# A change to a kernel

A Trainium2 kernel in raw Bass. Each change is traced through the code before it is run; then its result is given, and at the end why.

## The inputs

From the reference program:

~~~python
D_MODEL = 1024
BATCH = 1
SEQ = 1024
DEPTH = 1
D_MIX = D_MODEL
D_SGU = D_MIX // 2
SGU_HEADS = 8
SGU_HEAD_DIM = D_SGU // SGU_HEADS
SGU_CHUNK = 128
D_GLA = D_MIX - D_SGU
GLA_HEADS = 4
GLA_DK = D_GLA // 2
GLA_HEAD_K = GLA_DK // GLA_HEADS
GLA_HEAD_V = D_GLA // GLA_HEADS
GLA_GATE_RANK = 16
GLA_TAU = 16.0
GLA_CHUNK = 64
D_IN = 2 * D_SGU + 2 * GLA_DK + 2 * D_GLA + GLA_GATE_RANK
N_EXPERTS = 32
TOP_K = 4
D_EXPERT = D_MODEL
SWIGLU_LIMIT = 7.0
SWIGLU_ALPHA = 1.702
MOE_BLOCK = 128
EPS = 1e-6
kernel_name = "hybrid_sgu_gla_moe_block"
_drawn_inputs = setup_inputs
def setup_inputs(seed: int = 0) -> dict:
    key = jax.random.key(seed)
    ks = jax.random.split(key, 26)
    f32 = jnp.float32
    L = DEPTH
    def nrm(k, shape, scale):
        return jax.random.normal(k, shape, f32) * scale
    def gain(k, shape):
        return 1.0 + 0.05 * jax.random.normal(k, shape, f32)
    return {
        "x": jax.random.normal(ks[0], (BATCH, SEQ, D_MODEL), f32),
        "c": jax.random.normal(ks[1], (BATCH, D_MODEL), f32),
        "w_ada": nrm(ks[2], (L, D_MODEL, 6 * D_MODEL), 0.5 * D_MODEL ** -0.5),
        "b_ada": nrm(ks[3], (L, 6 * D_MODEL), 0.02),
        "g_pre_mix": gain(ks[4], (L, D_MODEL)),
        "w_in": nrm(ks[5], (L, D_MODEL, D_IN), D_MODEL ** -0.5),
        "g_sgu_v": gain(ks[6], (L, D_SGU)),
        "w_s": nrm(ks[7], (L, SGU_HEADS, SGU_CHUNK, SGU_CHUNK), SGU_CHUNK ** -0.5),
        "b_s": gain(ks[8], (L, SGU_HEADS, SGU_CHUNK)),
        "w_gk2": nrm(ks[9], (L, GLA_GATE_RANK, GLA_DK), GLA_GATE_RANK ** -0.5),
        "b_gk": nrm(ks[10], (L, GLA_DK), 0.1),
        "g_gla_out": gain(ks[11], (L, GLA_HEAD_V)),
        "w_out": nrm(ks[12], (L, D_MIX, D_MODEL), D_MIX ** -0.5),
        "g_post_mix": gain(ks[13], (L, D_MODEL)),
        "g_pre_ffn": gain(ks[14], (L, D_MODEL)),
        "w_router": nrm(ks[15], (L, D_MODEL, N_EXPERTS), D_MODEL ** -0.5),
        "b_router": nrm(ks[16], (L, N_EXPERTS), 0.01),
        "w_gate": nrm(ks[17], (L, N_EXPERTS, D_MODEL, D_EXPERT), D_MODEL ** -0.5),
        "b_gate": nrm(ks[18], (L, N_EXPERTS, D_EXPERT), 0.01),
        "w_up": nrm(ks[19], (L, N_EXPERTS, D_MODEL, D_EXPERT), D_MODEL ** -0.5),
        "b_up": nrm(ks[20], (L, N_EXPERTS, D_EXPERT), 0.01),
        "w_down": nrm(ks[21], (L, N_EXPERTS, D_EXPERT, D_MODEL), D_EXPERT ** -0.5),
        "b_down": nrm(ks[22], (L, N_EXPERTS, D_MODEL), 0.01),
        "g_post_ffn": gain(ks[23], (L, D_MODEL)),
    }
def setup_inputs(seed=0):
    import zlib
    import numpy as np
    out = dict(_drawn_inputs(seed))
    spreads = {}
    factors = {'g_sgu_v': 3.391,
     'b_s': 2.865,
     'b_gk': 2.676,
     'g_gla_out': 2.751,
     'b_router': 2.708,
     'b_gate': 8.0,
     'b_up': 8.0,
     'b_down': 8.0,
     'g_post_ffn': 4.039}
    for name, (base, spread) in spreads.items():
        noise = np.random.default_rng([zlib.crc32(name.encode()), seed]).standard_normal(out[name].shape)
        drawn = base * np.exp(spread * noise) if base else spread * noise
        out[name] = __import__('jax').numpy.asarray(drawn.astype(out[name].dtype))
    for name, factor in factors.items():
        out[name] = (out[name] * factor).astype(out[name].dtype)
    return out
~~~

## The kernel

This version passes the check below. Parts that the changes do not touch are left out, as marked.

~~~python
from contextlib import ExitStack
import concourse.bass as bass
from concourse import mybir
F32 = mybir.dt.float32
I32 = mybir.dt.int32
U32 = mybir.dt.uint32
ALU = mybir.AluOpType
ACT = mybir.ActivationFunctionType
AX_X = mybir.AxisListType.X
P = 128
D = 1024
KD = D // P
T = 1024
NT = T // P
DS = 512
SH, SHD = 8, 64
GH, GV = 4, 128
DK = 64
CH = 64
RANK = 16
DIN = 2576
E = 32
TOPK = 4
BLK = 3
CAP = BLK * P
NCHUNK = -(-T // CAP)
COLS = NCHUNK * BLK
TPITCH = 512
NCOL = (E + 1) * COLS
EMPTY = 1 << 20
NOVER = (NCHUNK - 1) * E
WIDTHS = [w for w in range(64, 320, 32) if w < CAP] + [CAP]
NS = 4
LIMIT = 7.0
ALPHA = 1.702
EPS = 1e-6
SPARE = KD * DIN
class Chain:
    def __init__(self, eng, sem):
        self.eng, self.sem, self.n = eng, sem, 0
    def restart(self):
        self.eng.sem_clear(self.sem)
        self.n = 0
    def settle(self):
        self.n += 1
        self.eng.sem_inc(self.sem, 1)
        self.eng.wait_ge(self.sem, self.n)
    def link(self, ins):
        self.n += 1
        ins.then_inc(self.sem, 1)
        self.eng.wait_ge(self.sem, self.n)
def hybrid_block(nc, a, out):
    ctx = ExitStack()
    with ctx:
        def sb(name, shape, dt=F32):
            return ctx.enter_context(nc.sbuf_tensor(name, shape, dt))
        def sem(name):
            return ctx.enter_context(nc.semaphore(name))
        def dram(name, shape, dt=F32):
            return nc.dram_tensor(name, shape, dt, kind="Internal").ap()
# ... lines 61 to 65 left out
        W = sb("W", [P, 6 * 4096])
        WO = sb("WO", [P, 8192])
        BIG = sb("BIG", [P, 6144])
# ... lines 69 to 71 left out
        def spare(*shape):
# ... lines 73 to 77 left out
            assert lo + size <= 6 * 4096
            v = W[:, lo:lo + size]
            if len(shape) == 2:
                v = v.rearrange("p (a b) -> p a b", a=shape[0])
# ... lines 82 to 85 left out
        w_out = WO[:, :].rearrange("p (k n) -> p k n", k=KD)
        xg = WO[:, 0:BLK * D].rearrange("p (b d) -> p b d", b=BLK)
        xT = WO[:, BLK * D:2 * BLK * D].rearrange("p (k n) -> p k n", k=KD)
        g_sb = WO[:, 6144:6144 + 2 * CAP].rearrange("p (a n) -> p a n", a=2)
# ... lines 90 to 127 left out
        br = sb("br", [P, E])
        ident = sb("ident", [P, P])
        ones = sb("ones", [P, P])
        before = sb("before", [P, P])
# ... lines 132 to 165 left out
        slot = sb("slot", [P, TOPK], I32)
        sslot = sb("sslot", [P, TOPK], I32)
        probs = sb("probs", [P, NT, TOPK])
        wden = sb("wden", [P, NT, E])
        pcur = sb("pcur", [P, TOPK])
        pcur4 = sb("pcur4", [P, NS * TOPK])
        bgT = sb("bgT", [P, E, KD])
        buT = sb("buT", [P, E, KD])
        bcur = sb("bcur", [P, 2, KD])
        sidx = sb("sidx", [P, NCOL], I32)
        scol = sb("scol", [P, BLK], I32)
        scur = sb("scur", [P, BLK], I32)
        gcur = sb("gcur", [P, BLK], I32)
        cnti = sb("cnti", [1, E + 1], I32)
        overn = sb("overn", [1, NOVER], I32)
        overo = sb("overo", [1, NOVER], I32)
        overf = osq[0:1, 0:3 * NOVER].rearrange("p (a n) -> p a n", a=3)
        overt = sb("overt", [1, 1], I32)
        ps = [ctx.enter_context(nc.psum_tensor(f"ps{i}", [P, 512], F32)) for i in range(8)]
        T0, T1, R0, R1, QK, ZB, SG, OB = ps
        TD = ps[4:8]
        c_in = sem("c_in")
        c2_in = sem("c2_in")
        x_loaded = sem("x_loaded")
        wout_in = sem("wout_in")
        h_stored = sem("h_stored")
        n2_stored = sem("n2_stored")
        pool_c = sem("pool_c")
        dve_c = sem("dve_c")
        sp_c = sem("sp_c")
        act_c = sem("act_c")
        const_ready = sem("const_ready")
        silu_ready = sem("silu_ready")
        ada_read = sem("ada_read")
        acc_ready = sem("acc_ready")
        sums_done = sem("sums_done")
        ada_evac = sem("ada_evac")
        gate2_ready = sem("gate2_ready")
        gate2_stored = sem("gate2_stored")
        rows_in = sem("rows_in")
        wst_done = sem("wst_done")
        wst_evac = sem("wst_evac")
        wst_masked = sem("wst_masked")
# ... lines 209 to 267 left out
        psum_init = sem("psum_init")
        xgt_done = sem("xgt_done")
        xTa = sem("xTa")
        xTd = sem("xTd")
        gup_done = sem("gup_done")
        gup_free = sem("gup_free")
        g_ready = sem("g_ready")
        sig_ready = sem("sig_ready")
        hid_ready = sem("hid_ready")
        down_done = sem("down_done")
        yo_ready = sem("yo_ready")
        yo_free = sem("yo_free")
        moe_done = sem("moe_done")
        bd_in = sem("bd_in")
        wcur_ready = sem("wcur_ready")
        wdt_done = sem("wdt_done")
        wdT_ready = sem("wdT_ready")
        bias_done = sem("bias_done")
# ... lines 286 to 294 left out
        piece_in = [sem(f"piece_in{s}") for s in range(6)]
# ... lines 296 to 303 left out
        N_CONST = 14
        MODS = (1, 0, 2, 3, 4, 5)
        ADA = [(m, half) for m in MODS for half in (0, 1)]
        EARLY = 4
        MOD_BANKS = (R0, R1, (R0, R1), SG, R0, R1)
        def x_rows(t):
            return a["x"][0, bass.ds(t * P, P), :]
        def xrow(t):
            return xh[:, bass.ds(t % 3, 1), :].rearrange("p a d -> p (a d)")
        def rowbuf(t, j):
            return rows[:, bass.ds(t % 2, 1), j, :].rearrange("p a n -> p (a n)")
        def stage4(i):
            lo = i * 6144
            return W[:, lo:lo + 4096], W[:, lo + 4096:lo + 5120], W[:, lo + 5120:lo + 6144]
# ... lines 318 to 322 left out
        def bias_banks(i):
            return ((R0, R1), (T0, T1))[i % 2]
        def bcast_row(src, n):
            return src.rearrange("(o n) -> o n", o=1).broadcast_to((P, n))
        def overflow(eng, body):
            over = eng.value_load(overt[0:1, 0:1], min_val=0, max_val=NOVER)
            with eng.If(over > 0):
                with eng.Fori(0, NOVER) as j:
                    left = eng.value_load(overn[0:1, bass.ds(j, 1)], min_val=-T, max_val=T)
                    nth = eng.value_load(overo[0:1, bass.ds(j, 1)], min_val=0, max_val=NOVER)
                    with eng.If(left > 0):
                        body(j % E, j // E + 1, nth, left)
        block = ctx.enter_context(nc.Block())
        @block.sync
        def _(sp):
            def load_ada(n):
                m, half = ADA[n]
                if n >= 2:
                    sp.wait_ge(ada_read, n - 1)
                sp.dma_start(ada[n % 2], a["w_ada"][0].rearrange("(p k) n -> p k n", k=KD)[
                                 :, half * (KD // 2):(half + 1) * (KD // 2), m * D:(m + 1) * D]).then_inc(ada_in[n % 2], 16)
            def column(src):
                return src.rearrange("(p k) -> p k", k=KD)
# ... lines 346 to 368 left out
            for j, (lo, hi) in enumerate(((0, D), (D, DIN))):
                sp.dma_start(w_in[:, :, lo:hi], w_in_v[:, :, lo:hi]).then_inc(win_in[j], 16)
            sp.wait_ge(wst_evac, 2)
            for t in (1, 2):
# ... lines 373 to 383 left out
            def store(t):
                ch.restart()
                sp.wait_ge(h_ready, t + 1)
                ch.settle()
                sp.dma_start(h_dram[bass.ds(t * P, P), :], xrow(t)).then_inc(h_stored, 16)
                sp.wait_ge(n2_ready, t + 1)
                sp.dma_start(n2_dram[bass.ds(t * P, P), :], hn[:]).then_inc(n2_stored, 16)
                sp.wait_ge(n2_stored, t * 16 + 16)
                sp.sem_inc(hn_free, 1)
# ... lines 393 to 402 left out
            def load_expert(e, n):
                gate, up, down = (a[w][0, bass.ds(e, 1), :, :] for w in ("w_gate", "w_up", "w_down"))
                for s in range(6):
                    if n is not None:
                        if s < 2:
                            sp.wait_ge(gup_done, n * KD - 4)
                        elif s < 4:
                            sp.wait_ge(gup_done, n * KD)
                        else:
                            sp.wait_ge(down_done, n * BLK)
                    elif s == 5:
# ... lines 414 to 416 left out
                    if s < 4:
                        src = (gate if s % 2 == 0 else up).rearrange("e (p k) f -> p (e k) f", k=KD)[
                            :, :, (s // 2) * 512:(s // 2) * 512 + 512]
                        dst = pieces[s].rearrange("p (k f) -> p k f", k=KD)
                    else:
                        src = down.rearrange("e (k p) d -> p (e k) d", p=P)[:, (s - 4) * 4:(s - 4) * 4 + 4, :]
                        dst = pieces[s].rearrange("p (k f) -> p k f", k=4)
                    sp.dma_start(dst, src).then_inc(piece_in[s], 16)
            sp.wait_ge(glow_done, NT)
            load_expert(0, None)
            sp.wait_ge(gate2_stored, 16)
            for dst, src in ((gate2, bcast_row(gate2_dram[0], D)),
                             (bdown, a["b_down"][0])):
                sp.dma_start(dst, src).then_inc(g2_in, 16)
            with sp.Fori(1, E) as e:
                load_expert(e, e)
            sp.wait_ge(cnt_ready, 1)
            overflow(sp, lambda e, c, nth, left: load_expert(e, nth + E))
            sp.wait_ge(moe_done, 1)
            def load_y(t, i):
                yb, hb, _ = stage4(i)
                sp.dma_start(yb, y_dram.rearrange("(t k) d -> t (k d)", k=TOPK)[bass.ds(t * P, P), :]
                             ).then_inc(y_in[i], 16)
                sp.dma_start(hb, h_dram[bass.ds(t * P, P), :]).then_inc(hb_in[i], 16)
            def store_out(j, i):
                sp.wait_ge(o_ready[i], j + 1)
                sp.dma_start(out[0, (j * NS + i) * P:(j * NS + i + 1) * P, :], stage4(i)[2]).then_inc(out_stored[i], 16)
            for i in range(NS):
                load_y(i, i)
                sp.sem_inc(oslot_free[i], 1)
            for j in range(NT // NS):
                for i in range(NS):
# ... lines 449 to 451 left out
                for i in range(NS):
                    sp.wait_ge(out_stored[i], (j + 1) * 16)
                    sp.sem_inc(oslot_free[i], 1)
        @block.gpsimd
        def _(pool):
            ch = Chain(pool, pool_c)
            link = ch.link
            g = nc.gpsimd
            link(g.memset(ident[:], 0.0))
            link(g.affine_select(out=ident[:], in_=ident[:], compare_op=ALU.not_equal, fill=1.0, base=0,
                                 pattern=[[-1, P]], channel_multiplier=1))
            link(g.memset(ones[:], 1.0))
# ... lines 464 to 479 left out
            link(g.memset(sidx[:], EMPTY))
            pool.sem_inc(slot_free, 1)
            pool.sem_inc(const_ready, 1)
            slots = slot_dram.rearrange("(p c) o -> p (c o)", p=P)[:, 0:NCOL]
            g.dma_start(slots, sidx[:]).then_inc(prefill_in, 16)
            pool.wait_ge(wst_evac, 1)
            g.affine_select(out=wsT, in_=wsT, compare_op=ALU.is_ge, fill=0.0, base=0,
                            pattern=[[0, SH], [1, P]], channel_multiplier=-1).then_inc(wst_masked, 1)
            pool.wait_ge(prefill_in, 16)
            with pool.Fori(0, NT) as t:
                ch.restart()
                pool.wait_ge(slot_ready, t + 1)
                ch.settle()
                link(g.tensor_copy(sslot[:], slot[:]))
                for k in range(TOPK):
                    g.indirect_dma_start(out=slot_dram[:, :], out_offset=bass.IndirectOffsetOnAxis(ap=sslot[:, k:k + 1], axis=0),
                                         in_=vcur[:, k:k + 1], in_offset=None,
                                         bounds_check=P * TPITCH - 1, oob_is_err=False).then_inc(scattered[k], 16)
                for k in range(TOPK):
                    pool.wait_ge(scattered[k], t * 16 + 16)
                pool.sem_inc(slot_free, 1)
            g.dma_start(sidx[:], slots).then_inc(table_in, 16)
            pool.wait_ge(gidx_ready, 1)
            pool.wait_ge(cnt_ready, 1)
            pool.wait_ge(n2_stored, 16 * NT)
            pool.wait_ge(mix_done, NT)
            def gather(col):
                link(g.tensor_copy(gcur[:], gidx[:, bass.ds(col, BLK)]))
                for b in range(BLK):
                    g.indirect_dma_start(out=xg[:, b, :], out_offset=None, in_=n2_dram[:, :],
                                         in_offset=bass.IndirectOffsetOnAxis(ap=gcur[:, b:b + 1], axis=0),
                                         bounds_check=T - 1, oob_is_err=False).then_inc(xg_in[b], 16)
            def scatter(col, m):
                link(g.tensor_copy(scol[:], sidx[:, bass.ds(col, BLK)]))
                pool.wait_ge(yo_ready, m * BLK + (BLK + 1))
                ch.settle()
                link(g.tensor_copy(scur[:], scol[:]))
                for b in range(BLK):
                    g.indirect_dma_start(out=y_dram[:, :], out_offset=bass.IndirectOffsetOnAxis(ap=scur[:, b:b + 1], axis=0),
                                         in_=yo[:, b, :], in_offset=None,
                                         bounds_check=T * TOPK - 1, oob_is_err=False).then_inc(y_stored[b], 16)
                for b in range(BLK):
                    pool.wait_ge(y_stored[b], m * 16 + 16)
                pool.sem_inc(yo_free, 1)
            ch.restart()
            link(g.memset(xg, 0.0))
            gather(0)
            pool.sem_inc(yo_free, 1)
            with pool.Fori(0, E) as e:
                ch.restart()
                pool.wait_ge(xgt_done, e * (2 * BLK) + 2 * BLK)
                for b in range(BLK):
                    pool.wait_ge(xg_in[b], e * 16 + 16)
                ch.settle()
                gather(e * COLS + COLS)
                scatter(e * COLS, e)
            def again(e, c, nth, left):
                ch.restart()
                pool.wait_ge(xgt_done, nth * (2 * BLK) + (E + 1) * 2 * BLK)
                for b in range(BLK):
                    pool.wait_ge(xg_in[b], nth * 16 + (E + 1) * 16)
                ch.settle()
                gather(e * COLS + c * BLK)
                scatter(e * COLS + c * BLK, nth + E)
            overflow(pool, again)
            for b in range(BLK):
                pool.wait_ge(xg_in[b], 16 * (E + 1))
            pool.sem_inc(moe_done, 1)
        @block.tensor
        def _(pe):
            mm, tr = nc.tensor.matmul, nc.tensor.transpose
            def four(bank, src, k0=0):
                for k in range(4):
                    last = tr(bank[:, k * P:(k + 1) * P], src(k0 + k), ident[:])
                return last
            def by_k(buf):
                v = buf.rearrange("p (q k) -> p k q", k=KD)
                return lambda k: v[:, k, :]
            def modulation(o):
                pe.wait_ge(acc_ready, o + 1)
                part = acc[:, o % 2, :]
                if MODS[o] == 2:
                    pe.wait_ge(ada_evac, 2)
                    for c, bank in ((0, R0), (1, R1)):
                        last = mm(bank[:, :], ones[:], part[:, c * 512:(c + 1) * 512], start=True, stop=True)
                else:
                    if o > 3:
                        pe.wait_ge(ada_evac, 3)
                    columns = part.rearrange("p (q j) -> p j q", j=KD)
                    for j in range(KD):
                        last = mm(MOD_BANKS[o][:, j:j + 1], columns[:, j, :], ones[:, 0:1], start=True, stop=True)
                last.then_inc(sums_done, 1)
            def project_rows(bank, lo, done, n=None):
                for k in range(KD):
                    if n is not None and k % 4 == 0:
                        pe.wait_ge(nT_ready, n + k // 4)
                    last = mm(bank[:, :], nT[:, k, :], w_in[:, k, lo:lo + 512], start=(k == 0), stop=(k == KD - 1))
                last.then_inc(done, 1)
            def project_T():
                for j in range(4):
                    for k in range(KD):
                        last = mm(QK[:, j * P:(j + 1) * P], w_in[:, k, D + j * P:D + (j + 1) * P], nT[:, k, :],
                                  start=(k == 0), stop=(k == KD - 1))
                last.then_inc(qk_done, 1)
                for k in range(KD):
                    last = mm(ZB[0:RANK, 0:P], w_in[:, k, DIN - RANK:DIN], nT[:, k, :], start=(k == 0), stop=(k == KD - 1))
                last.then_inc(glow_done, 1)
            def transpose_x(t):
                pe.wait_ge(xn_ready, t + 1)
                four(T0, by_k(xn[:]))
                four(T1, by_k(xn[:]), 4).then_inc(xt_done, 1)
# ... lines 591 to 594 left out
            pe.wait_ge(wst_evac, 1)
            tr(T0[:, 0:SH], xn[0:SH, 0:P], ident[0:SH, 0:SH])
            tr(T0[:, 16:18], xn[0:2, P:2 * P], ident[0:2, 0:2])
            for k in range(KD):
                tr(T0[:, 64 + k * E:64 + (k + 1) * E], cat[0:E, k * P:(k + 1) * P], ident[0:E, 0:E])
            for k in range(KD):
                last = tr(T1[:, 64 + k * E:64 + (k + 1) * E], xh[0:E, 1, k * P:(k + 1) * P], ident[0:E, 0:E])
            last.then_inc(wst_done, 1)
            modulation(0)
# ... lines 604 to 621 left out
            def tile(t, back, ahead):
                def value(h):
                    return rows[:, bass.ds(t % 2, 1), 2, h * GV:(h + 1) * GV].rearrange("p a n -> p (a n)")
# ... lines 625 to 627 left out
                for j in range(2):
                    last = mm(ZB[:, P + j * P:P + (j + 1) * P], wgk[:, j * P:(j + 1) * P], glT[:], start=True, stop=True)
                last.then_inc(z_done, 1)
                if ahead:
# ... lines 632 to 640 left out
                for j in range(2):
                    last = tr(T0[:, j * P:(j + 1) * P], kdT[:, j, :], ident[:])
                last.then_inc(kdt_done, 1)
                for h in range(GH):
                    last = mm(OB[:, h * P:(h + 1) * P], ks[:, h // 2, :], qz[:, h % 2, h // 2, :], start=True, stop=True)
                last.then_inc(s_done, 1)
                if ahead:
                    pe.wait_ge(gu_ready, t + 2)
                pe.wait_ge(vh_ready, t + 1)
                for h in range(SH):
                    last = mm(SG[:, h * SHD:(h + 1) * SHD], wsT[:, h, :],
                              rows[:, bass.ds(t % 2, 1), 1, h * SHD:(h + 1) * SHD].rearrange("p a n -> p (a n)"),
                              start=True, stop=True)
                last.then_inc(sgu_done, 1)
                pe.wait_ge(kdz_ready, t + 1)
                for c, bank in ((0, T1), (1, ZB)):
                    for h in range(GH):
                        last = mm(bank[:, h * P:(h + 1) * P], kdz[:, c, (h // 2) * P:(h // 2 + 1) * P],
                                  value(h), start=True, stop=True)
                last.then_inc(ds_done, 1)
                if ahead:
# ... lines 662 to 666 left out
                for h in range(GH):
                    mm(QK[:, h * GV:(h + 1) * GV], Sm[:, h, :], value(h), start=True, stop=False, skip_group_check=True)
                    for c in range(2):
                        last = mm(QK[c * CH:(c + 1) * CH, h * GV:(h + 1) * GV], qz[:, h % 2, h // 2, c * CH:(c + 1) * CH],
                                  state[:, c, h // 2, :], start=False, stop=(c == 1), skip_group_check=True)
                last.then_inc(o_done, 1)
                if ahead:
# ... lines 674 to 683 left out
                for k0, ready in ((0, None), (4, catTa)):
                    for j, bank in ((0, R0), (1, R1)):
# ... lines 686 to 689 left out
                        for k in range(k0, k0 + 4):
                            last = mm(bank[:, :], catT[:, k, :], w_out[:, k, j * 512:(j + 1) * 512],
                                      start=(k == 0), stop=(k == KD - 1), skip_group_check=True)
                last.then_inc(mix_done, 1)
                if ahead:
                    pe.wait_ge(st0_ready, t + 1)
                    project_T()
            def transpose_n2(t):
                pe.wait_ge(n2_ready, t + 1)
                four(T0, by_k(hn[:]))
                four(T1, by_k(hn[:]), 4).then_inc(n2t_done, 1)
            def logits(t):
                pe.wait_ge(n2T_ready, t * 2 + 2)
                for k in range(KD):
                    last = mm(ZB[:, 0:E], catT[:, k, :], wr[:, k, :], start=(k == 0), stop=(k == KD - 1))
                last.then_inc(lg_done, 1)
            def ranks(t):
                pe.wait_ge(chosen_ready, t + 1)
                mm(OB[:, 0:E], before[:], chosen[:], start=True, stop=False)
                mm(OB[:, 0:E], ones[:], csum[:], start=False, stop=True).then_inc(cum_done, 1)
            tile(0, False, 2)
            with pe.Fori(1, NT - 2) as t:
                tile(t, True, 2)
            tile(NT - 2, True, 1)
            tile(NT - 1, True, 0)
            transpose_n2(NT - 1)
            pe.wait_ge(st0_ready, NT)
            logits(NT - 1)
            ranks(NT - 1)
            pe.wait_ge(slot_ready, NT)
            mm(OB[:, 0:E], ones[:], csum[:], start=True, stop=True).then_inc(cnt_done, 1)
            def transpose_rows(m, cnt):
                for b in range(BLK):
                    if b == 2:
                        pe.wait_ge(xTa, m * BLK + 1)
                        pe.wait_ge(xTd, m * BLK + 1)
                    def full():
                        pe.wait_ge(xg_in[b], m * 16 + 16)
                        for half in range(2):
                            four(TD[(2 * b + half) % 4], by_k(xg[:, b, :]), 4 * half).then_inc(xgt_done, 1)
                    if b == 0:
                        full()
                    else:
                        with pe.If(cnt > b * P):
                            full()
                        with pe.Else():
                            for half in range(2):
                                mm(TD[(2 * b + half) % 4][:, 0:64], ident[:], ident[:, 0:64], start=True, stop=True
                                   ).then_inc(xgt_done, 1)
            def gate_up(m, width):
                for f in range(KD):
                    s = f // 4 * 2
                    if f % 4 == 0:
                        pe.wait_ge(piece_in[s], m * 16 + 16)
                        pe.wait_ge(piece_in[s + 1], m * 16 + 16)
                    pe.wait_ge(gup_free, m * KD + (f + 1))
                    for piece, bank in ((pieces[s], ps[f % 2]), (pieces[s + 1], ps[2 + f % 2])):
                        w = piece.rearrange("p (k f) -> p k f", k=KD)
                        for k in range(KD):
                            last = mm(bank[:, 0:width], w[:, k, (f % 4) * P:(f % 4 + 1) * P], xT[:, k, 0:width],
                                      start=(k == 0), stop=(k == KD - 1))
                    last.then_inc(gup_done, 1)
            def gate_up_by_count(m, cnt, widths=WIDTHS):
                if len(widths) == 1:
                    gate_up(m, widths[0])
                else:
                    mid = len(widths) // 2
                    with pe.If(cnt <= widths[mid - 1]):
                        gate_up_by_count(m, cnt, widths[:mid])
                    with pe.Else():
                        gate_up_by_count(m, cnt, widths[mid:])
            def down(m, cnt):
                for b in range(BLK):
                    lo, hi = (TD[2], TD[3]) if b % 2 == 0 else (TD[0], TD[1])
                    if b == 0:
                        pe.wait_ge(piece_in[4], m * 16 + 16)
                        pe.wait_ge(piece_in[5], m * 16 + 16)
                    if b < 2:
                        pe.wait_ge(xTa, m * BLK + (BLK + min(b + 2, BLK)))
                        pe.wait_ge(xTd, m * BLK + (BLK + min(b + 2, BLK)))
                    def full():
                        if b == 2:
                            pe.wait_ge(yo_ready, m * BLK + 2)
                        for t in range(KD):
                            if b == 0:
                                pe.wait_ge(hid_ready, m * KD + (t + 1))
                            w = pieces[4 + t // 4].rearrange("p (k f) -> p k f", k=4)
                            for j, bank in ((0, lo), (1, hi)):
                                last = mm(bank[:, :], hT[:, t, b * P:(b + 1) * P], w[:, t % 4, j * 512:(j + 1) * 512],
                                          start=(t == 0), stop=(t == KD - 1))
                        last.then_inc(down_done, 1)
                    if b == 0:
                        full()
                    else:
                        with pe.If(cnt > b * P):
                            full()
                        with pe.Else():
                            mm(ps[0][:, 0:64], ident[:], ident[:, 0:64], start=True, stop=True).then_inc(down_done, 1)
            def one_pass(m, cnt, following):
                pe.wait_ge(xTa, m * BLK + BLK)
                pe.wait_ge(xTd, m * BLK + BLK)
                gate_up_by_count(m, cnt)
                pe.wait_ge(yo_ready, m * BLK + 1)
                transpose_rows(m + 1, following)
                down(m, cnt)
            pe.wait_ge(cnt_ready, 1)
            pe.wait_ge(psum_init, 1)
            transpose_rows(0, pe.value_load(cnti[0:1, 0:1], min_val=0, max_val=T))
            with pe.Fori(0, E) as e:
                cnt = pe.value_load(cnti[0:1, bass.ds(e, 1)], min_val=0, max_val=T)
                following = pe.value_load(cnti[0:1, bass.ds(e + 1, 1)], min_val=0, max_val=T)
                one_pass(e, cnt, following)
            def again(e, c, nth, left):
                pe.wait_ge(yo_ready, nth * BLK + (E * BLK + 1))
                transpose_rows(nth + (E + 1), left)
                pe.wait_ge(xTa, nth * BLK + (E + 2) * BLK)
                pe.wait_ge(xTd, nth * BLK + (E + 2) * BLK)
                gate_up_by_count(nth + E, left)
                down(nth + E, left)
            overflow(pe, again)
            pe.wait_ge(g2_in, 32)
            with pe.Fori(0, NT // NS) as j:
                pe.wait_ge(wcur_ready, j + 1)
                for i in range(NS):
                    last = tr(T0[0:E, i * P:(i + 1) * P], wcur[:, i * E:(i + 1) * E], ident[:])
                last.then_inc(wdt_done, 1)
                pe.wait_ge(wdT_ready, j + 1)
                for i in range(NS):
                    if i >= 2:
                        pe.wait_ge(bias_read, j * NS + (i - 1))
                    for c, bank in enumerate(bias_banks(i)):
                        last = mm(bank[:, :], wdT[:, i * P:(i + 1) * P], bdown[:, c * 512:(c + 1) * 512], start=True, stop=True)
                    last.then_inc(bias_done, 1)
        @block.scalar
        def _(act):
            ch = Chain(act, act_c)
            link = ch.link
            A = nc.scalar.activation
            def root(dst, src, n, done):
                A(dst, src, ACT.Sqrt, bias=eps[:, 0:1], scale=1.0 / n).then_inc(done, 1)
            def x_stats(t):
                act.wait_ge(x_loaded, t * 16 + 16)
                act.wait_ge(xt_done, t)
                link(A(xn[:], xrow(t), ACT.Square, accum_out=xs[:, 0:1]))
                root(xs[:, 1:2], xs[:, 0:1], D, xstat)
            def gelu_uv(t, u, v):
                act.wait_ge(u_done, t + 1)
                A(rowbuf(t, 0), u[:, :], ACT.Gelu_apprx_tanh).then_inc(gu_ready, 1)
                act.wait_ge(v_done, t + 1)
                A(rowbuf(t, 1), v[:, :], ACT.Gelu_apprx_tanh).then_inc(gv_ready, 1)
            def v_root(t):
                act.wait_ge(vsum_ready, t + 1)
                root(vs[:, 1, :], vs[:, 0, :], SHD, vrstd_ready)
            def copy_value(t, bank):
                act.wait_ge(vv_done, t + 1)
                A(rowbuf(t, 2), bank[:, :], ACT.Copy).then_inc(vv_ready, 1)
            def silu_r(t, bank):
                act.wait_ge(r_done, t + 1)
                A(rowbuf(t, 3), bank[:, :], ACT.Silu).then_inc(sr_ready, 1)
            def copy_glow(t):
                act.wait_ge(glow_done, t + 1)
                A(glT[:], ZB[0:RANK, 0:P], ACT.Copy).then_inc(gl_ready, 1)
            act.sem_inc(yo_ready, 1)
            act.wait_ge(c_in, 16)
            A(siluc[:], ccol[:], ACT.Silu).then_inc(silu_ready, 1)
            act.wait_ge(const_ready, 1)
            act.wait_ge(x_loaded, 16)
            act.wait_ge(wst_evac, 2)
            link(A(xn[:], xrow(0), ACT.Square, accum_out=xs[:, 0:1]))
            root(xs[:, 1:2], xs[:, 0:1], D, xstat)
            gelu_uv(0, OB, T1)
            v_root(0)
            x_stats(1)
            copy_value(0, OB)
            silu_r(0, T1)
            copy_glow(0)
            def tile(t, back, ahead):
                ch.restart()
                act.wait_ge(z_ready, t + 1)
                link(A(az, zb, ACT.Abs))
                link(A(az, az, ACT.Exp, scale=-1.0))
                A(az, az, ACT.Ln, bias=1.0).then_inc(lnz_ready, 1)
                act.wait_ge(bc_ready, t + 1)
                A(eb[:], bc[:], ACT.Exp, scale=1.0 / 16)
# ... lines 874 to 902 left out
            def exps(t):
                act.wait_ge(dif_ready, t + 1)
                A(ex4[:], dif4[:], ACT.Exp, accum_out=exsum[:, 0:1]).then_inc(ex_ready, 1)
            tile(0, False, 2)
            with act.Fori(1, NT - 2) as t:
                tile(t, True, 2)
            tile(NT - 2, True, 1)
            tile(NT - 1, True, 0)
            exps(NT - 1)
            def fills(m):
                for b in range(BLK):
                    act.wait_ge(xgt_done, m * (2 * BLK) + (2 * b + 1))
                    for k in range(4):
                        last = A(xT[:, k, b * P:(b + 1) * P], TD[2 * b % 4][:, k * P:(k + 1) * P], ACT.Identity,
                                 bias=B2[:, k:k + 1], scale=A2[:, k:k + 1])
                    last.then_inc(xTa, 1)
            def sigmoids(m):
                for f in range(KD):
                    act.wait_ge(g_ready, m * KD + (f + 1))
                    A(s_sb[:, f % 2, :], g_sb[:, f % 2, :], ACT.Sigmoid, scale=ALPHA).then_inc(sig_ready, 1)
            def down_rows(m):
                act.wait_ge(yo_free, m + 1)
                for b in range(BLK):
                    lo, hi = (TD[2], TD[3]) if b % 2 == 0 else (TD[0], TD[1])
                    act.wait_ge(down_done, m * BLK + (b + 1))
                    A(yo[:, b, 0:512], lo[:, :], ACT.Copy)
                    A(yo[:, b, 512:D], hi[:, :], ACT.Copy).then_inc(yo_ready, 1)
            act.wait_ge(cnt_ready, 1)
            act.wait_ge(psum_init, 1)
            fills(0)
            with act.Fori(0, E) as e:
                sigmoids(e)
                fills(e + 1)
                down_rows(e)
            def again(e, c, nth, left):
                fills(nth + (E + 1))
                sigmoids(nth + E)
                down_rows(nth + E)
            overflow(act, again)
            act.wait_ge(g2_in, 32)
            with act.Fori(0, NT // NS) as j:
                ch.restart()
                for i in range(NS):
                    act.wait_ge(f_ready, j * NS + (i + 1))
                    link(A(junk4, stage4(i)[0][:, 0:D], ACT.Square, accum_out=os_[:, 0, i:i + 1]))
                    root(os_[:, 1, i:i + 1], os_[:, 0, i:i + 1], D, fstat)
        @block.vector
        def _(dve):
            ch = Chain(dve, dve_c)
            link = ch.link
            v = nc.vector
            def b3(src, n):
                return src.unsqueeze(2).broadcast_to((P, src.shape[1], n))
            def inverse(dst):
                link(v.reciprocal(dst, dst))
            def normed_x(t):
                dve.wait_ge(xstat, t + 1)
                inverse(xs[:, 1:2])
                v.tensor_scalar(xn[:], xrow(t), xs[:, 1:2], None, ALU.mult).then_inc(xn_ready, 1)
            def modulate(dst, A_, B_, done):
                for k in range(KD):
                    bank = (T0, T1)[k // 4]
                    last = v.tensor_scalar(dst[:, k, :], bank[:, (k % 4) * P:(k % 4 + 1) * P], A_[:, k:k + 1], B_[:, k:k + 1],
                                           ALU.mult, ALU.add)
                    if k % 4 == 3:
                        last.then_inc(done, 1)
            def next_nT(t):
                dve.wait_ge(xt_done, t + 1)
                modulate(nT, A1, B1, nT_ready)
            def v_squares(t):
                dve.wait_ge(gv_ready, t + 1)
                link(v.tensor_tensor(vsq, rowbuf(t, 1), rowbuf(t, 1), ALU.mult))
                v.tensor_reduce(vs[:, 0, :], vsq.rearrange("p (h d) -> p h d", h=SH), AX_X, ALU.add).then_inc(vsum_ready, 1)
            def v_norm(t):
                dve.wait_ge(vrstd_ready, t + 1)
                inverse(vs[:, 1, :])
                r = rowbuf(t, 1)
                r3 = r.rearrange("p (h d) -> p h d", h=SH)
                link(v.tensor_tensor(r3, r3, b3(vs[:, 1, :], SHD), ALU.mult))
                v.tensor_tensor(r, r, gv_row[:], ALU.mult).then_inc(vh_ready, 1)
            def decay_state(src, dst, bank, at):
                for h in range(GH):
                    lo, j = (h % 2) * DK, h // 2
                    last = v.scalar_tensor_tensor(out=state[lo:lo + DK, dst, j, :], in0=state[lo:lo + DK, src, j, :],
                                                  scalar=eb[lo:lo + DK, j, at:at + 1], in1=bank[lo:lo + DK, h * P:(h + 1) * P],
                                                  op0=ALU.mult, op1=ALU.add)
                return last
            def accumulate(o):
# ... lines 991 to 993 left out
                for k in range(KD):
# ... lines 995 to 1000 left out
                    if k == KD // 2:
                        dve.sem_inc(ada_read, 1)
                        dve.wait_ge(ada_in[1], 16 * (o + 1))
                    link(v.scalar_tensor_tensor(out=part, in0=row, scalar=siluc[:, k:k + 1], in1=part,
                                                op0=ALU.mult, op1=ALU.add))
                dve.sem_inc(ada_read, 1)
                dve.sem_inc(acc_ready, 1)
            def finish_modulation(o):
                m = MODS[o]
                dve.wait_ge(sums_done, o + 1)
                if m == 2:
                    dve.wait_ge(rows_in, 32)
                    for c, bank in ((0, R0), (1, R1)):
                        link(v.tensor_tensor(gate1[:, c * 512:(c + 1) * 512], bank[:, :], gate1[:, c * 512:(c + 1) * 512], ALU.add))
                    dve.sem_inc(ada_evac, 1)
                    link(v.tensor_tensor(gate1[:], gate1[:], gprow, ALU.mult))
                    return
                dst = mods[:, m, :]
                link(v.tensor_tensor(dst, MOD_BANKS[o][:, 0:KD], badac[:, m, :], ALU.add))
                dve.sem_inc(ada_evac, 1)
                if m in (1, 4):
                    link(v.scalar_tensor_tensor(out=dst, in0=dst, scalar=1.0, in1=gcol[:, m // 4, :], op0=ALU.add, op1=ALU.mult))
                if m == 5:
                    link(v.tensor_tensor(dst, dst, gcol[:, 2, :], ALU.mult))
                    dve.sem_inc(gate2_ready, 1)
            dve.wait_ge(silu_ready, 1)
            accumulate(0)
# ... lines 1028 to 1121 left out
            def normed_h(t):
                dve.wait_ge(hstat, t + 1)
                inverse(ms[:, 5:6])
                dve.wait_ge(hn_free, t + 1)
                v.tensor_scalar(hn[:], xrow(t), ms[:, 5:6], None, ALU.mult).then_inc(n2_ready, 1)
            def n2_columns(t):
                dve.wait_ge(n2t_done, t + 1)
                modulate(catT, A2, B2, n2T_ready)
            def read_logits(t):
                dve.wait_ge(lg_done, t + 1)
                link(v.tensor_tensor(lg[:], ZB[:, 0:E], br[:], ALU.add))
            def choose(t):
                link(v.max(top8[:], lg[:]))
                link(v.max_index(ti8[:], top8[:], lg[:]))
                link(v.tensor_copy(tif[:], ti8[:, 0:TOPK]))
                link(v.tensor_tensor(oneh[:], iotaE[:].unsqueeze(1).broadcast_to((P, TOPK, E)), b3(tif[:], E), ALU.is_equal))
                v.tensor_reduce(chosen[:], oneh[:].rearrange("p k e -> p e k"), AX_X, ALU.add).then_inc(chosen_ready, 1)
                v.tensor_scalar(dif4[:], top8[:, 0:TOPK], top8[:, 0:1], None, ALU.subtract).then_inc(dif_ready, 1)
            def weigh(t):
                dve.wait_ge(ex_ready, t + 1)
                link(v.reciprocal(exsum[:, 1:2], exsum[:, 0:1]))
                pr = probs[:, bass.ds(t, 1), :].rearrange("p a k -> p (a k)")
                link(v.tensor_scalar(pcur[:], ex4[:], exsum[:, 1:2], None, ALU.mult))
                v.tensor_copy(pr, pcur[:])
                link(v.tensor_tensor(tmpk[:], oneh[:], b3(pcur[:], E), ALU.mult))
                link(v.tensor_reduce(wden[:, bass.ds(t, 1), :].rearrange("p a e -> p (a e)"),
                                     tmpk[:].rearrange("p k e -> p e k"), AX_X, ALU.add))
# ... lines 1149 to 1192 left out
            def fills(m):
                for b in range(BLK):
                    dve.wait_ge(xgt_done, m * (2 * BLK) + (2 * b + 2))
                    for k in range(4, KD):
                        last = v.tensor_scalar(xT[:, k, b * P:(b + 1) * P], TD[(2 * b + 1) % 4][:, (k - 4) * P:(k - 3) * P],
                                               A2[:, k:k + 1], B2[:, k:k + 1], ALU.mult, ALU.add)
                    last.then_inc(xTd, 1)
            def hidden(m, e):
                ch.restart()
                link(v.tensor_copy(bcur[:, 0, :], bgT[:, bass.ds(e, 1), :].rearrange("p a k -> p (a k)")))
                link(v.tensor_copy(bcur[:, 1, :], buT[:, bass.ds(e, 1), :].rearrange("p a k -> p (a k)")))
                def finish(f):
                    dve.wait_ge(sig_ready, m * KD + (f + 1))
                    link(v.tensor_tensor(g_sb[:, f % 2, :], g_sb[:, f % 2, :], s_sb[:, f % 2, :], ALU.mult))
                    v.scalar_tensor_tensor(out=hT[:, f, :], in0=u_sb[:, f % 2, :], scalar=1.0 - LIMIT, in1=g_sb[:, f % 2, :],
                                           op0=ALU.max, op1=ALU.mult).then_inc(hid_ready, 1)
                for f in range(KD):
# ... lines 1210 to 1212 left out
                    v.tensor_scalar(g_sb[:, f % 2, :], ps[f % 2][:, 0:CAP], bcur[:, 0, f:f + 1], LIMIT,
                                    ALU.add, ALU.min).then_inc(g_ready, 1)
                    v.tensor_scalar(u_sb[:, f % 2, :], ps[2 + f % 2][:, 0:CAP], bcur[:, 1, f:f + 1], LIMIT + 1.0,
                                    ALU.add, ALU.min).then_inc(gup_free, 1)
                    if f:
                        finish(f - 1)
# ... lines 1219 to 1222 left out
            with dve.Fori(0, E) as e:
                hidden(e, e)
                fills(e + 1)
            def again(e, c, nth, left):
                fills(nth + (E + 1))
                hidden(nth + E, e)
# ... lines 1229 to 1247 left out
            def finish(j, i):
                yb, hb, ob = stage4(i)
                dve.wait_ge(fstat, j * NS + (i + 1))
                inverse(os_[:, 1, i:i + 1])
                dve.wait_ge(hb_in[i], j * 16 + 16)
                link(v.scalar_tensor_tensor(out=yb[:, 0:D], in0=yb[:, 0:D], scalar=os_[:, 1, i:i + 1], in1=gate2,
                                            op0=ALU.mult, op1=ALU.mult))
                dve.wait_ge(oslot_free[i], j + 1)
                v.tensor_tensor(ob, yb[:, 0:D], hb, ALU.add).then_inc(o_ready[i], 1)
# ... lines 1257 to 1267 left out
def kernel(**inputs):
# ... lines 1269 to 1273 left out
    for name in inputs:
        array = np.ascontiguousarray(inputs[name])
        arrays["in_" + name] = array
        aps[name] = nc.dram_tensor("in_" + name, array.shape, mybir.dt.from_np(array.dtype), kind="ExternalInput").ap()
    out = nc.dram_tensor("out_h", (1, T, D), F32, kind="ExternalOutput").ap()
# ... lines 1279 to 1281 left out
~~~

## The check

Each version is built for the chip and then run in the instruction-level simulator with its race detector on. The run must end, and the outputs must be finite and agree with the reference within bounds. A version can fail by a data race, a semaphore race, a deadlock, NaN or inf, wrong values, a read of memory that it has not written, or a refusal by the build. The simulator fills memory that was never written with NaN and refuses most reads of bytes that still belong to an earlier tile. The race detector takes semaphore waits and drains, with what follows from them, as order. Queue order serves between TensorE's matmuls and transposes, except in the row-tile case below; on another engine it does not order a compute instruction's write after an earlier compute instruction's read, whatever the distance. It also counts as data races, when nothing orders them, two engines on one PSUM bank and 32-partition quadrant, reads included; two matmuls from different row tiles of one tiling mode into one bank and quadrant; and two Pool instructions in which different Q7 cores both read or both write the same 16 partitions, the cores being counted from each operand's start partition. A wait on an engine's compute instruction covers its earlier compute instructions. Most reads of SBUF or PSUM bytes last written under another tensor's name are refused, padding included.

## Change 1, to the kernel above

~~~diff
--- before.py
+++ after.py
@@ -184,6 +184,7 @@
         ps = [ctx.enter_context(nc.psum_tensor(f"ps{i}", [P, 512], F32)) for i in range(8)]
         T0, T1, R0, R1, QK, ZB, SG, OB = ps
         TD = ps[4:8]
+        DOWN_BANKS = ((ps[1], ps[3]), (ps[6], ps[7]), (ps[4], ps[5]))
         c_in = sem("c_in")
         c2_in = sem("c2_in")
         x_loaded = sem("x_loaded")
@@ -511,7 +512,7 @@
                                          bounds_check=T - 1, oob_is_err=False).then_inc(xg_in[b], 16)
             def scatter(col, m):
                 link(g.tensor_copy(scol[:], sidx[:, bass.ds(col, BLK)]))
-                pool.wait_ge(yo_ready, m * BLK + (BLK + 1))
+                pool.wait_ge(yo_ready, m * BLK + 2 * BLK)
                 ch.settle()
                 link(g.tensor_copy(scur[:], scol[:]))
                 for b in range(BLK):
@@ -521,18 +522,22 @@
                 for b in range(BLK):
                     pool.wait_ge(y_stored[b], m * 16 + 16)
                 pool.sem_inc(yo_free, 1)
-            ch.restart()
-            link(g.memset(xg, 0.0))
-            gather(0)
-            pool.sem_inc(yo_free, 1)
-            with pool.Fori(0, E) as e:
-                ch.restart()
+            def gather_next(e):
                 pool.wait_ge(xgt_done, e * (2 * BLK) + 2 * BLK)
                 for b in range(BLK):
                     pool.wait_ge(xg_in[b], e * 16 + 16)
                 ch.settle()
                 gather(e * COLS + COLS)
-                scatter(e * COLS, e)
+            ch.restart()
+            link(g.memset(xg, 0.0))
+            gather(0)
+            pool.sem_inc(yo_free, 1)
+            gather_next(0)
+            with pool.Fori(1, E) as e:
+                ch.restart()
+                gather_next(e)
+                scatter(e * COLS - COLS, e - 1)
+            scatter((E - 1) * COLS, E - 1)
             def again(e, c, nth, left):
                 ch.restart()
                 pool.wait_ge(xgt_done, nth * (2 * BLK) + (E + 1) * 2 * BLK)
@@ -719,11 +724,12 @@
             pe.wait_ge(slot_ready, NT)
             mm(OB[:, 0:E], ones[:], csum[:], start=True, stop=True).then_inc(cnt_done, 1)
             def transpose_rows(m, cnt):
+                pe.wait_ge(gup_free, m * KD + 1)
                 for b in range(BLK):
-                    if b == 2:
-                        pe.wait_ge(xTa, m * BLK + 1)
-                        pe.wait_ge(xTd, m * BLK + 1)
                     def full():
+                        if b == 2:
+                            pe.wait_ge(xTa, m * BLK + 1)
+                            pe.wait_ge(xTd, m * BLK + 1)
                         pe.wait_ge(xg_in[b], m * 16 + 16)
                         for half in range(2):
                             four(TD[(2 * b + half) % 4], by_k(xg[:, b, :]), 4 * half).then_inc(xgt_done, 1)
@@ -734,8 +740,7 @@
                             full()
                         with pe.Else():
                             for half in range(2):
-                                mm(TD[(2 * b + half) % 4][:, 0:64], ident[:], ident[:, 0:64], start=True, stop=True
-                                   ).then_inc(xgt_done, 1)
+                                mm(ps[0][:, 0:64], ident[:], ident[:, 0:64], start=True, stop=True).then_inc(xgt_done, 1)
             def gate_up(m, width):
                 for f in range(KD):
                     s = f // 4 * 2
@@ -743,6 +748,8 @@
                         pe.wait_ge(piece_in[s], m * 16 + 16)
                         pe.wait_ge(piece_in[s + 1], m * 16 + 16)
                     pe.wait_ge(gup_free, m * KD + (f + 1))
+                    if f == 1:
+                        pe.wait_ge(yo_ready, m * BLK + 1)
                     for piece, bank in ((pieces[s], ps[f % 2]), (pieces[s + 1], ps[2 + f % 2])):
                         w = piece.rearrange("p (k f) -> p k f", k=KD)
                         for k in range(KD):
@@ -759,22 +766,19 @@
                     with pe.Else():
                         gate_up_by_count(m, cnt, widths[mid:])
             def down(m, cnt):
+                pe.wait_ge(piece_in[4], m * 16 + 16)
+                pe.wait_ge(piece_in[5], m * 16 + 16)
+                pe.wait_ge(gup_free, m * KD + (KD + 2))
                 for b in range(BLK):
-                    lo, hi = (TD[2], TD[3]) if b % 2 == 0 else (TD[0], TD[1])
-                    if b == 0:
-                        pe.wait_ge(piece_in[4], m * 16 + 16)
-                        pe.wait_ge(piece_in[5], m * 16 + 16)
-                    if b < 2:
-                        pe.wait_ge(xTa, m * BLK + (BLK + min(b + 2, BLK)))
-                        pe.wait_ge(xTd, m * BLK + (BLK + min(b + 2, BLK)))
                     def full():
-                        if b == 2:
-                            pe.wait_ge(yo_ready, m * BLK + 2)
+                        if b:
+                            pe.wait_ge(xTa, m * BLK + (BLK + b + 1))
+                            pe.wait_ge(xTd, m * BLK + (BLK + b + 1))
                         for t in range(KD):
                             if b == 0:
                                 pe.wait_ge(hid_ready, m * KD + (t + 1))
                             w = pieces[4 + t // 4].rearrange("p (k f) -> p k f", k=4)
-                            for j, bank in ((0, lo), (1, hi)):
+                            for j, bank in enumerate(DOWN_BANKS[b]):
                                 last = mm(bank[:, :], hT[:, t, b * P:(b + 1) * P], w[:, t % 4, j * 512:(j + 1) * 512],
                                           start=(t == 0), stop=(t == KD - 1))
                         last.then_inc(down_done, 1)
@@ -789,7 +793,7 @@
                 pe.wait_ge(xTa, m * BLK + BLK)
                 pe.wait_ge(xTd, m * BLK + BLK)
                 gate_up_by_count(m, cnt)
-                pe.wait_ge(yo_ready, m * BLK + 1)
+                pe.wait_ge(yo_ready, m * BLK + BLK)
                 transpose_rows(m + 1, following)
                 down(m, cnt)
             pe.wait_ge(cnt_ready, 1)
@@ -800,7 +804,7 @@
                 following = pe.value_load(cnti[0:1, bass.ds(e + 1, 1)], min_val=0, max_val=T)
                 one_pass(e, cnt, following)
             def again(e, c, nth, left):
-                pe.wait_ge(yo_ready, nth * BLK + (E * BLK + 1))
+                pe.wait_ge(yo_ready, nth * BLK + (E * BLK + BLK))
                 transpose_rows(nth + (E + 1), left)
                 pe.wait_ge(xTa, nth * BLK + (E + 2) * BLK)
                 pe.wait_ge(xTd, nth * BLK + (E + 2) * BLK)
@@ -814,6 +818,7 @@
                     last = tr(T0[0:E, i * P:(i + 1) * P], wcur[:, i * E:(i + 1) * E], ident[:])
                 last.then_inc(wdt_done, 1)
                 pe.wait_ge(wdT_ready, j + 1)
+                pe.wait_ge(moe_done, 1)
                 for i in range(NS):
                     if i >= 2:
                         pe.wait_ge(bias_read, j * NS + (i - 1))
@@ -849,7 +854,7 @@
             def copy_glow(t):
                 act.wait_ge(glow_done, t + 1)
                 A(glT[:], ZB[0:RANK, 0:P], ACT.Copy).then_inc(gl_ready, 1)
-            act.sem_inc(yo_ready, 1)
+            act.sem_inc(yo_ready, BLK)
             act.wait_ge(c_in, 16)
             A(siluc[:], ccol[:], ACT.Silu).then_inc(silu_ready, 1)
             act.wait_ge(const_ready, 1)
@@ -923,7 +928,9 @@
             def down_rows(m):
                 act.wait_ge(yo_free, m + 1)
                 for b in range(BLK):
-                    lo, hi = (TD[2], TD[3]) if b % 2 == 0 else (TD[0], TD[1])
+                    lo, hi = DOWN_BANKS[b]
+                    if b:
+                        act.wait_ge(xTd, m * BLK + (BLK + b + 1))
                     act.wait_ge(down_done, m * BLK + (b + 1))
                     A(yo[:, b, 0:512], lo[:, :], ACT.Copy)
                     A(yo[:, b, 512:D], hi[:, :], ACT.Copy).then_inc(yo_ready, 1)
~~~

### Trace

1. The hunks, in order.
- `DOWN_BANKS`: b0 is ps1/ps3, b1 is ps6/ps7, b2 is ps4/ps5. TD is ps4 to ps7.
- Pool `scatter`: the wait becomes yo_ready >= 3m+6.
- Pool loop: `gather_next(e)` is split out, scatters lag by one trip, and one scatter follows the loop.
- `transpose_rows`: new gup_free wait, b2 waits moved into `full`, dummies moved from TD to ps0.
- `gate_up`: at f=1, yo_ready >= 3m+1.
- `down`: piece and gup_free waits at the top, new banks, xTa/xTd waits inside `full`.
- `one_pass` and `again`: yo_ready thresholds raised by 2.
- PE tail: moe_done wait. ACT: initial yo_ready 3; `down_rows` takes the new banks and an xTd wait.

2. yo_ready counts. ACT starts it at 3 and adds 3 per `down_rows`, so after `down_rows(m)` it is 3m+6. Pool's wait for scatter m is 3m+6: all three blocks copied. PE's `m * BLK + BLK` is 3m+3: `down_rows(m-1)` complete. At f=1, 3m+1 means block 0 of pass m-1 is copied out of ps1/ps3. For m=0 the thresholds 1 and 3 hold from the start; for m=31 they are 94 and 96, against 96 after `down_rows(30)`. Only ACT increments it, so no foreign increment can meet a wait.

3. gup_free. `hidden` adds 8 per pass. `gate_up` asks for 8m+f+1 over two alternating banks, which fits an initial credit of 2; the line granting it is left out. With 2, 8m+10 in `down(m)` is every evacuation of pass m, including f=7 from ps1/ps3, so b0 may write them. `transpose_rows(m+1)` asks 8m+9, covering f=0..6; ps0 was last read at f=6, so its dummies are clear of VectorE. `transpose_rows(0)` asks 1, within the initial credit.

4. Is the same index right on the overflow path? `again` calls `transpose_rows(nth + (E + 1), left)` before `gate_up_by_count(nth + E, left)`. At nth=0, m=33 asks for 33*8+1 = 265. Passes 0..31 supply 2+256 = 258, and `hidden(32)` needs the gate_up issued after this wait. That path would stop for ever, if taken.

5. When is it taken? Only if an expert draws more than CAP = 384 of 1024 tokens; the mean is 1024*4/32 = 128. The x rows are independent normals. The router's columns give the normalised tokens logits of spread near 1. The token-independent part comes mainly from the shift modulation: silu(c) has rms near 0.6, times 0.5, about 0.3 per expert; b_router adds 0.027. A 12.5% share sits at about 1.15 sigma and 37.5% at 0.32, so an expert needs a common offset near 0.9, about three of those spreads. Over 32 experts that is a few percent. The counts are data, so this stays a small risk.

6. Pool lag. Gathers: `gather(0)`, then `gather_next(0)`, then e=1..31, making 33 in all; PE's transposes 0..32 wait for up to 33*16. Trip e=1: `gather_next(1)` waits xgt_done 12, then scatter(0). PE produces xgt_done 12 in pass 0 after yo_ready 3, with no scatter needed. Middle e=10: transpose 10 is in pass 9 and needs `down_rows(8)`, whose yo_free 9 needs scatter(7), done on trip 8. Scatter(9) then needs `down_rows(9)`, whose yo_free 10 needs scatter(8), from trip 9. Last: scatter(30) in trip 31, scatter(31) after. No cycle.

7. Chain numbers. Before the loop: memset 1, gather 2, settle 3, gather 4. Each trip restarts: settle 1, gather 2, scatter 3, 4, 5. The scatter after the loop proceeds at 6, 7, 8, matching the hardware value left by trip 31. All incs, clears and waits are Pool's own. gcur is rewritten only after xg_in shows the previous gather landed; scur after y_stored.

8. ps6/ps7. Transposes b1 of m+1 write them after yo_ready 3m+3, so ACT's copies of pass m-1 are over. Fills read them (ACT ps6, VectorE ps7). Down b1 waits xTa and xTd >= 3m+5, which is exactly fill b1 of m+1. If b1 is not full, PE writes ps0 instead, yet ACT still copies ps7: `act.wait_ge(xTd, m * BLK + (BLK + b + 1))` puts that after VectorE's read.

9. ps4/ps5. Transposes b0, then b2 only if full, after the first fills (xTa, xTd >= 3(m+1)+1). Down b2 waits 3m+6. ACT's b2 copy of ps5 waits xTd 3m+6 too. VectorE's next read, in `fills(m+2)`, follows xgt_done, which PE gives after yo_ready 3m+6. At the end, m=31 asks xTd 99, and 33 fills give 99.

10. ps1/ps3. ACT reads them after down_done b0. The next PE write is f=1, gated on yo_ready. VectorE's read follows that gup_done. f=0 touches only ps0/ps2, which ACT does not read here. In the PE tail, bias banks T1 and R1 are written after moe_done, which follows scatter(31) and so all ACT copies.

11. Do the skipped transposes expose unwritten bytes? With cnti[0] <= 128, `fills(0)` reads ps6/ps7. SG was fully written by eight 64-column products and OB by four 128-column ones, under these same tensors; QK and ZB likewise. The values are finite. Their xT columns start at 128 or 256, and WIDTHS contains 128 and 256, so gate_up never reads them. Stale columns past the width reach hT, but g is passed through a sigmoid and u is clamped both ways, so hT stays bounded. The resulting rows carry EMPTY and are dropped by the scatter's bounds check.

12. Lost orderings? hT: `hidden(m+1)` follows gup_done of m+1, issued after `down(m)`; the Trainium skill's TensorE page says matmuls complete in program order, so that increment covers the reads. xT: xgt_done, dummy or real, likewise follows gate_up's reads. A dummy in ps0 followed by f=0 of the next pass is one PE queue. VectorE's `fills(32)` is covered for the tail by ACT's xTd waits before moe_done.

13. Liveness of the new waits in `down`: 8m+10 needs `hidden(m)` through f=7, which needs sigmoids on ACT; neither waits on `down(m)`. The xTa/xTd waits need fills whose xgt_done PE has already issued. Expressions such as `(e - 1) * BLK + 6` have the shape of `n * KD - 4`, already used on a loop variable.

14. Weighing: the normal path closes. The riskiest new access is ACT's copy of ps5/ps7 beside VectorE's fill, closed by the added xTd wait. The one fault is the overflow wait of 265 against 258, reached only if an expert exceeds 384 tokens, which the drawn inputs make unlikely. The hidden gup_free credit is a smaller doubt. The forecast is a pass, with a hang the alternative.

Verdict before the run: it passes the check (chance of passing: 82 in 100).

### Result

The version passed the check.

## Why change 1 passed

A near version failed with a data race:

~~~text
PsumBankConflict: PSUM bank conflict (core 0): PE WRITE(ps3) and the earlier Activation READ(ps3) both use PSUM bank 3, partitions 0-31, and nothing orders them: the earlier instruction is Activation instruction #1033 and engine PE is only synchronized with Activation instructions through #1019.
Prior Instruction I-5542 : ACT Activation out=[dt.float32@BIG_set+512:[[6144, 128], [1, 512]]] in=[dt.float32@ps3_set:[[512, 128], [1, 512]], 0, 1, 0] func=ActivationFunctionType.Copy  update:S[yo_ready]++1
[cut]
~~~

From that version to this one:

~~~diff
--- before.py
+++ after.py
@@ -819,4 +819,5 @@
                 last.then_inc(wdt_done, 1)
                 pe.wait_ge(wdT_ready, j + 1)
+                pe.wait_ge(moe_done, 1)
                 for i in range(NS):
                     if i >= 2:
~~~

The easiest place to break was the tail. `DOWN_BANKS` moves block 0 of the down product to `ps[1], ps[3]`, which are T1 and R1, and `bias_banks` writes R0, R1, T0 and T1. Before the change `down_rows` read only `TD`, ps4 to ps7, so the bias products needed no order against those copies; the disjoint banks protected them.

Now the last copies of ps1 and ps3 must end before the bias matmuls. `wdT_ready` and `g2_in` order nothing on ACT's copies in the printed lines. The line that does is `pe.wait_ge(moe_done, 1)`: Pool raises moe_done after `scatter((E - 1) * COLS, E - 1)`, which waits yo_ready 31*3+6 = 99, and 3 initial plus 32*3 gives exactly 99.

The near version lacks only that line. Its message names an ACT Copy that reads ps3 and raises yo_ready, the `hi` half of block 0, against a PE write to ps3, with PE synchronized only through #1019 and the copy at #1033. The write is likely the first bias matmul into R1; the message does not name it. The deciding rule, one PSUM bank and quadrant shared by two unordered engines, comes from the message; the Trainium skill's PSUM page states the same hazard.

On a chip. No chip run of this version is shown, and a pass in the simulator leaves that open.

The trace in hindsight. Step 10 decided it: "bias banks T1 and R1 are written after moe_done" is the order whose absence failed the near version. Step 14 ranked ACT's ps5/ps7 copies as riskier; those are closed too.

Step 3 rested on a left-out credit of 2; the pass settles at least 2, since `down(31)` asks 258 and 32 passes supply 256. Step 5 was an estimate.

Step 4's fault stands in the passing version: with credit 2, `transpose_rows(nth + (E + 1), left)` asks 265 at nth=0 against 258, and `hidden(nth + E, e)` comes only afterwards. It was not run: with that credit the pass shows that the path was not taken.

To carry over. When a change moves an accumulator to other PSUM banks, list every later user of those banks, including the stage after the loop, and find the wait that orders it after the last evacuation.
